# A change to a kernel

A Trainium2 kernel in Tile. Each change is traced through the code before it is run; then its result is given, and at the end why.

## The inputs

From the reference program:

~~~python
D_MODEL = 1024
BATCH = 1
SEQ = 512
DEPTH = 1
EPS = 1e-6
D_FF = 2816
FFN_RES_WEIGHT = 0.5
CONV_DIM = D_MODEL
CONV_K = 3
GLA_HEADS = 4
GLA_DK = D_MODEL // 2 // GLA_HEADS
GLA_DV = D_MODEL // GLA_HEADS
GLA_QK = GLA_HEADS * GLA_DK
GLA_V = GLA_HEADS * GLA_DV
GATE_RANK = 16
GATE_TAU = 16.0
CHUNK = 64
IN_SIZES = (CONV_DIM, CONV_DIM, CONV_DIM, GLA_QK, GLA_QK, GLA_V, GATE_RANK, GLA_V, D_MODEL, D_MODEL)
IN_COLS = sum(IN_SIZES)
SPLIT_POINTS = tuple(int(s) for s in np.cumsum(IN_SIZES)[:-1])
kernel_name = 'hybrid_conv_gla_macaron_block'
_drawn_inputs = setup_inputs
def setup_inputs(seed: int = 0) -> dict:
    key = jax.random.key(seed)
    ks = jax.random.split(key, 20)
    f32 = jnp.float32
    def nrm(k, shape, fan_in):
        return jax.random.normal(k, shape, f32) * (fan_in ** -0.5)
    def gain(k, shape):
        return 1.0 + 0.02 * jax.random.normal(k, shape, f32)
    L = DEPTH
    return {
        'x': jax.random.normal(ks[0], (BATCH, SEQ, D_MODEL), f32),
        'norm_ffn1_g': gain(ks[1], (L, D_MODEL)),
        'ffn1_w_gu': nrm(ks[2], (L, D_MODEL, 2 * D_FF), D_MODEL),
        'ffn1_w_down': nrm(ks[3], (L, D_FF, D_MODEL), D_FF),
        'norm_mix_g': gain(ks[4], (L, D_MODEL)),
        'w_in': nrm(ks[5], (L, D_MODEL, IN_COLS), D_MODEL),
        'conv_w': nrm(ks[6], (L, CONV_K, CONV_DIM), CONV_K),
        'gate_w_up': nrm(ks[7], (L, GATE_RANK, GLA_QK), GATE_RANK),
        'gate_b': 0.1 * jax.random.normal(ks[8], (L, GLA_QK), f32),
        'gla_norm_g': gain(ks[9], (L, GLA_V)),
        'w_out_conv': nrm(ks[10], (L, CONV_DIM, D_MODEL), CONV_DIM),
        'w_out_gla': nrm(ks[11], (L, GLA_V, D_MODEL), GLA_V),
        'w_o': nrm(ks[12], (L, D_MODEL, D_MODEL), D_MODEL),
        'norm_ffn2_g': gain(ks[13], (L, D_MODEL)),
        'ffn2_w_gu': nrm(ks[14], (L, D_MODEL, 2 * D_FF), D_MODEL),
        'ffn2_w_down': nrm(ks[15], (L, D_FF, D_MODEL), D_FF),
        'final_norm_g': gain(ks[16], (D_MODEL,)),
    }
def setup_inputs(seed=0):
    import zlib
    import numpy as np
    out = dict(_drawn_inputs(seed))
    spreads = {}
    factors = {'norm_ffn1_g': 4.843,
     'norm_mix_g': 2.903,
     'gate_b': 4.974,
     'gla_norm_g': 101.154,
     'norm_ffn2_g': 36.029,
     'final_norm_g': 23.427}
    for name, (base, spread) in spreads.items():
        noise = np.random.default_rng([zlib.crc32(name.encode()), seed]).standard_normal(out[name].shape)
        drawn = base * np.exp(spread * noise) if base else spread * noise
        out[name] = __import__('jax').numpy.asarray(drawn.astype(out[name].dtype))
    for name, factor in factors.items():
        out[name] = (out[name] * factor).astype(out[name].dtype)
    return out
~~~

## The kernel

This version passes the check below. Parts that the changes do not touch are left out, as marked.

~~~python
from contextlib import ExitStack
import concourse.bass as bass
import concourse.tile as tile
from concourse import mybir
from concourse.masks import make_identity
from concourse._compat import with_exitstack
F32 = mybir.dt.float32
F32R = mybir.dt.float32r
I32 = mybir.dt.int32
AF = mybir.ActivationFunctionType
ALU = mybir.AluOpType
ENG = mybir.EngineType
P = 128
S = 512
D = 1024
KD = D // P
DFF = 2816
KF = DFF // P
# ... lines 19 to 24 left out
NTB = S // P
EPS = 1e-6
TAU = 16.0
CB, CC, CU, QO, KO, VO = 0, 1024, 2048, 3072, 3584, 4096
# ... lines 29 to 34 left out
def k_parts(kt):
    return [(k0, min(8, kt - k0)) for k0 in range(0, kt, 8)]
def single(mat, kt, col):
    return [(mat, k0, nk, (col,), P) for k0, nk in k_parts(kt)]
def group(mat, kt, cols, slow=False):
    parts = [(0, 1), (1, 1)] if slow else [(0, 2)]
    parts += [(k0, 2) for k0 in range(2, kt, 2)]
    return [(mat, k0, nk, tuple(cols), P) for k0, nk in parts]
def full(mat, kt):
    return [(mat, k, 1, (0,), 1024) for k in range(kt)]
def unit_cols(u):
    return u[2] * len(u[3]) * u[4]
HW = 256
def order(firsts):
    seq = []
    n = len(firsts)
    for i, s in enumerate(firsts):
        if i == 0:
            seq += [(s, "m1"), (s, "p2")]
        seq += [(s, "q6"), (s, "p5"), (s, "q7")]
        if i + 1 < n:
            t = firsts[i + 1]
            seq += [(t, "m1"), (s, "p4")]
            seq += [(t, "p2"), (s, "p3")] if i + 2 < n else [(s, "p3")]
        else:
            seq += [(s, "p2"), (s, "p4"), (s, "p3")]
    return seq
PLAIN1, PLAIN2 = 4, 4
PLAN = []
STEPS = []
ENDS = []
def units(us):
    for u in us:
        STEPS.append((len(PLAN), None))
        PLAN.append(u)
def sets(mat, pairs):
    firsts = []
    for cols in pairs:
        firsts.append(len(PLAN))
        PLAN.extend((mat, 4 * j, 4, (c,), HW) for c in cols for j in range(2))
    STEPS.extend(order(firsts))
# ... lines 76 to 81 stand in the diff
        subs = []
        for u in range(2):
            subs.append(len(PLAN))
            PLAN.extend((mat, 8 * w + 4 * j + 2 * u, 2, (col + 512 * c,), 512)
                        for c in range(2) for j in range(2))
        for p in SEQ:
            STEPS.extend((n, p) for n in subs)
def ffn_plan(up, down, plain, slow):
    units(group(up, KD, (0, DFF, P, DFF + P), slow))
    for f in range(2, plain):
        units(single(up, KD, f * P))
        units(single(up, KD, DFF + f * P))
    sets(up, [(s * HW, DFF + s * HW) for s in range(plain // 2, KF // 2)])
    wide_sets(down, WIDE)
    units(full(down, KF)[8 * WIDE :])
    ENDS.append(len(STEPS))
def mixer_plan():
    units(group("w_in", KD, (QO, KO, QO + P, KO + P)))
    for h in (2, 3):
        units(single("w_in", KD, QO + h * P))
        units(single("w_in", KD, KO + h * P))
    wide_sets("w_in", 1, VO)
    base = {"ga": GA, "gb": GB, "cb": CB, "r": RO}
    sets("w_in", [(CC + i * HW, CU + i * HW) if n == "conv" else
                  (base[n] + 2 * i * HW, base[n] + (2 * i + 1) * HW) for n, i in MSETS])
    for d in range(KD):
        units(single("w_out_conv", KD, d * P))
    sets("w_out_gla", [(4 * i * P, (4 * i + 2) * P) for i in range(2)])
    units(group("w_o", KD, (0, P, 2 * P, 3 * P)))
    for d in range(4, KD):
        units(single("w_o", KD, d * P))
    ENDS.append(len(STEPS))
ffn_plan("ffn1_w_gu", "ffn1_w_down", PLAIN1, True)
mixer_plan()
# ... lines 116 to 119 left out
def block_kernel(ctx: ExitStack, tc: tile.TileContext, xT, vecs, gf, gup, wgl, wts, out):
# ... lines 121 to 125 left out
    cnt = [0]
    pools = {}
    def phase(odd, **bufs):
        stack = ExitStack()
        for n, b in bufs.items():
            pools[n] = stack.enter_context(
                tc.tile_pool(name=n if n != "small" else odd, bufs=b, reuse_waits="tile"))
        return stack
    def tile_of(pool, shape, dtype=F32):
        cnt[0] += 1
        return pools[pool].tile(shape, dtype, tag=pool, name=f"{pool}{cnt[0]}")
    def T(dtype=F32):
        return tile_of("tp", [P, S], dtype)
    def MM():
        cnt[0] += 1
        return ps.tile([P, S], F32, tag="mm", name=f"mm{cnt[0]}")
    def AUX():
        cnt[0] += 1
        return pa.tile([P, S], F32, tag="aux", name=f"aux{cnt[0]}")
    ones = front.tile([P, P], F32, tag="ones", name="ones")
    fill = front.tile([P, 24], F32, tag="fill", name="fill")
    nc.gpsimd.memset(fill, 0.0)
    nc.gpsimd.memset(ones, 1.0)
    warm = AUX()
    for i in range(WARM):
        nc.tensor.matmul(warm[:, :P], ones, ones, start=True, stop=True)
    warm_act = front.tile([P, 1], F32, tag="warm_act", name="warm_act")
    nc.scalar.activation(warm_act, ones[:, 0:1], AF.Silu)
    vec = front.tile([P, NVEC], F32, tag="vec", name="vec")
    nc.scalar.dma_start(vec, vecs)
    dram = ctx.enter_context(tc.tile_pool(name="dram", bufs=1, space=bass.MemoryType.DRAM))
    def big(name):
        return keep.tile([P, KD, S], F32, tag="X", name=name)
    XS = [big("X")]
    x = [XS[0][:, k] for k in range(KD)]
    for n, b in (("wh", 3), ("wl", 3), ("op", 14)):
        pools[n] = ctx.enter_context(tc.tile_pool(name=n, bufs=b))
    acc_row = ctx.enter_context(tc.tile_pool(name="acc_row", bufs=1))
    class Weights:
        def __init__(self, ahead):
            self.ahead = ahead
            self.issued = 0
            self.taken = 0
            self.end = 0
            self.ready = []
# ... lines 171 to 178 stand in the diff
                if p == "m1":
                    after = STEPS[i - 1][1] is not None and PLAN[STEPS[i - 1][0]][4] > HW
                    wait = PLAN[n][4] == HW and after
                    self.loads.setdefault(max(lo, i - (8 if wait else first)), []).append(n)
                    first = 6
                    self.sums.setdefault(max(lo + 3, i - 3), []).append(n)
            self.fetch(lo)
        def fetch(self, at):
# ... lines 187 to 213 stand in the diff
                raw = self.raw[n]
            else:
                a11, a12, a21, a22, s3 = self.raw[n]
                raw = {"m1": a11, "p2": a12, "q6": a11, "p5": a21, "q7": s3, "p4": a22,
                       "p3": a12}[p]
            late = at >= len(STEPS) - TAIL or ENDS[0] - TAIL <= at < ENDS[0] - 2
            h = tile_of("op" if late else "wh", [P, 1024], F32R)
            l = tile_of("op" if late else "wl", [P, 1024], F32R)
            self.cast = nc.scalar.copy(h[:, :w], raw[:, :w]).ins
# ... lines 223 to 229 stand in the diff
            self.ready.append((h, l))
        def take(self, unit=None):
            n, p = STEPS[self.taken]
            assert unit is None or PLAN[n] == unit, (PLAN[n], unit)
            while self.issued < self.end and self.issued <= self.taken + self.ahead:
                self.issue()
            self.taken += 1
            return self.ready.pop(0)
    W = Weights(2)
    ident = front.tile([P, P], F32, tag="ident", name="ident")
# ... lines 240 to 257 stand in the diff
        n = len(cols)
        for u in group(mat, kt, cols, slow):
            h, l = W.take(u)
            for i in range(u[2]):
                k = u[1] + i
                for j, (w, a) in enumerate(((h, ah), (h, al), (l, ah))):
                    for c in range(n):
                        s = (i * n + c) * P
                        nc.tensor.matmul(o[c], w[:, s : s + P], a[k], start=k == 0 and j == 0,
                                         stop=k == kt - 1 and j == 2)
                if extra is not None:
                    extra(k)
        return o
    def split(v):
        h = T(F32R)
        l = T(F32R)
        nc.scalar.copy(h, v)
        nc.vector.tensor_tensor(out=l, in0=v, in1=h.bitcast(F32), op=ALU.subtract)
        return h, l
    def halves(dtype):
        t = tile_of("op", [P, 1024], dtype)
        return t[:, :S], t[:, S:]
    class Norm:
        def __init__(self, goff):
            self.goff = goff
            self.h, self.l = [], []
        def add(self, k, sooner=False):
            xh, xl = self.h, self.l
            if k == 0:
                self.acc = acc_row.tile([P, S], F32, tag="acc", name=f"acc{self.goff}")
            if k % 2 == 0:
                xh.extend(halves(F32R))
                xl.extend(halves(F32R))
            g = vec[:, self.goff + k : self.goff + k + 1]
            if sooner and k == 0:
                nc.vector.tensor_scalar(out=xh[k], in0=x[k], scalar1=g, scalar2=None,
                                        op0=ALU.mult)
            else:
                nc.scalar.activation(xh[k], x[k], AF.Copy, scale=g)
            nc.vector.scalar_tensor_tensor(
                out=xl[k], in0=x[k], scalar=g, in1=xh[k].bitcast(F32),
                op0=ALU.mult, op1=ALU.subtract,
            )
            if k == 0:
                nc.scalar.activation(self.acc, x[k], AF.Square)
            else:
                sq = T()
                nc.scalar.activation(sq, x[k], AF.Square)
                nc.vector.tensor_tensor(out=self.acc, in0=self.acc, in1=sq, op=ALU.add)
        def finish(self):
            return rstd_rows([self.acc], D)[0]
    def rstd_rows(accs, width):
        n = len(accs)
        cnt[0] += 1
        i = cnt[0]
        def small(tag):
            t = front.tile([P, HEADS * 16], F32, tag=tag, name=f"{tag}{i}")
            return t[:, : 16 * n]
        v, s, r, q = small("st_v"), small("st_s"), small("st_r"), small("st_q")
        for a, acc in enumerate(accs):
# ... lines 318 to 325 left out
                in0=t.rearrange("p (b c) -> p b c", c=32)[:, :, 0],
                scalar1=1.0 / width, scalar2=EPS, op0=ALU.mult, op1=ALU.add)
        newton_rsqrt(r, v, s, q)
        rows = []
        for a in range(n):
            t = T()
            nc.vector.tensor_copy(
                t.rearrange("p (b c) -> p b c", c=32),
                r[:, 16 * a : 16 * (a + 1)].unsqueeze(2).to_broadcast([P, 16, 32]))
            row = acc_row.tile([P, S], F32, tag="row", name=f"row{i}") if n == 1 else T()
            nc.vector.transpose(row, t)
            rows.append(row)
        return rows
    def newton_rsqrt(r, v, s, q):
        nc.scalar.activation(s, v, AF.Sqrt)
        nc.vector.reciprocal(s, s)
        nc.vector.tensor_tensor(out=q, in0=s, in1=s, op=ALU.mult)
        nc.vector.tensor_tensor(out=q, in0=q, in1=v, op=ALU.mult)
        nc.vector.tensor_scalar(out=q, in0=q, scalar1=-0.5, scalar2=1.5,
                                op0=ALU.mult, op1=ALU.add)
        nc.vector.tensor_tensor(out=r, in0=s, in1=q, op=ALU.mult)
    def mul(out_, a, b, eng=None):
        (eng or nc.vector).tensor_tensor(out=out_, in0=a, in1=b, op=ALU.mult)
    class Set:
        def __init__(self, group_, done):
            self.group = group_
            self.done = done
            self.bank = {}
            self.v = {}
        def run(self, p):
            b = {"m1": "b", "p2": "a", "q6": "b", "p5": "c", "q7": "b", "p4": "b", "p3": "c"}[p]
            fresh = b not in self.bank
            if fresh:
                self.bank[b] = MM()
# ... lines 360 to 371 stand in the diff
            if p == "m1" and self.forked:
                self.bank["a"] = MM()
                nc.scalar.copy(self.bank["a"], o)
            elif p in ("m1", "q6", "q7"):
                v = T()
                nc.scalar.copy(v, o)
                self.v[p] = v
            self.done(self, p)
        def first(self):
            if self.forked:
                return self.bank["a"]
            t = T()
            nc.vector.tensor_tensor(out=t, in0=self.bank["a"], in1=self.v["m1"], op=ALU.add)
            return t
    class Operands:
        ORDER = ("m1", "p2", "p5", "q6", "q7", "p4", "p3")
        def __init__(self, b):
            self.b = b
            self.parts = {}
            self.sums = set()
        def sum(self, p):
            b = self.b
            v = b(*{"m1": (0, 0), "p2": (1, 0), "p5": (0, 0), "q6": (0, 0), "q7": (0, 1),
                    "p4": (1, 0), "p3": (1, 1)}[p])
            if p not in self.sums:
                self.sums.add(p)
                if p == "p5":
                    nc.vector.tensor_tensor(out=v, in0=v, in1=b(0, 1), op=ALU.subtract)
                if p == "q6":
                    nc.vector.scalar_tensor_tensor(out=v, in0=b(1, 1), scalar=-1.0, in1=v,
                                                   op0=ALU.mult, op1=ALU.subtract)
                if p == "q7":
                    nc.vector.tensor_tensor(out=v, in0=b(1, 1), in1=v, op=ALU.subtract)
                if p == "p4":
# ... lines 406 to 408 left out
        def make(self, p):
            if p in self.parts:
                return
            i = self.ORDER.index(p)
# ... lines 413 to 415 left out
            h, l = (tile_of("op", [P, 1024], F32R) for _ in range(2))
            hv, lv = (t.rearrange("p (k t) -> p k t", t=HW) for t in (h, l))
# ... lines 418 to 422 left out
    class DownOperands:
# ... lines 424 to 426 left out
        def early(self):
            v = self.b(0, 1)
            nc.vector.tensor_tensor(out=v, in0=self.b(0, 0), in1=v, op=ALU.subtract)
        def minus(self, a, b):
            nc.vector.scalar_tensor_tensor(out=b, in0=a, scalar=-1.0, in1=b, op0=ALU.mult,
                                           op1=ALU.subtract)
        def make(self, p):
            if p in self.parts:
                return
            b = self.b
            if p == "q6":
                self.minus(b(1, 1), b(0, 1))
            if p == "q7":
                self.minus(b(0, 1), b(0, 0))
            if p == "p4":
                self.minus(b(0, 1), b(1, 0))
            v = b(*{"m1": (0, 0), "p5": (0, 1), "q6": (0, 1), "p2": (1, 0), "q7": (0, 0),
                    "p3": (1, 1), "p4": (1, 0)}[p])
            h, l = (tile_of("op", [P, 1024], F32R) for _ in range(2))
            hv, lv = (t.rearrange("p (k t) -> p k t", t=HW) for t in (h, l))
            nc.scalar.copy(hv, v)
            nc.vector.tensor_tensor(out=lv, in0=v, in1=hv.bitcast(F32), op=ALU.subtract)
            self.parts[p] = (h, l)
        def get(self, p):
            return self.parts[p]
    def natural_set(ops, banks, done, ahead=1):
        used = {"a"}
        for at, p in enumerate(SEQ):
            for q in SEQ[at : at + ahead + 1]:
                ops.make(q)
            n = {"m1": "b", "p2": "a", "q6": "b", "p5": "c", "q7": "b", "p4": "b", "p3": "c"}[p]
            fresh = n not in used
            used.add(n)
            o = banks[n]
# ... lines 461 to 477 stand in the diff
        seq = []
        while STEPS[at + len(seq)][1] is not None and PLAN[STEPS[at + len(seq)][0]][4] == HW:
            seq.append(STEPS[at + len(seq)])
        sets = {n: None for n, _ in seq}
        number = {n: i for i, n in enumerate(sets)}
        for n, i in number.items():
            sets[n] = make(i)
            sets[n].forked = i > 0
        for i, (n, p) in enumerate(seq):
            for n_, p_ in seq[i : i + ahead + 1]:
                sets[n_].group.make(p_)
            sets[n].run(p)
            for f in hooks.get((number[n], p), ()):
                f()
    def ffn(up, down, norm, nxt, plain, at):
        xh, xl = norm.h, norm.l
        rows = []
        def finish(k):
            if k == at:
                rows.append(norm.finish())
        o = mm_group(up, KD, (0, DFF, P, DFF + P), xh, xl, extra=finish, slow=nxt is not None)
        row = rows[0]
        xn, xn_tile = {}, []
        def normed(j, l):
            if (j, l) not in xn:
                t = slice(l * HW, (l + 1) * HW)
                if not xn:
                    xn_tile.append(tile_of("hidw", [P, 4, 4, HW]))
                v = xn_tile[0][:, len(xn)]
                for i in range(4):
                    k = 4 * j + i
                    nc.vector.scalar_tensor_tensor(
                        out=v[:, i], in0=x[k][:, t],
# ... lines 511 to 515 left out
        hid = []
        wides = []
        def new_hid():
            i = len(hid)
            if i < 4 * WIDE:
                if i % 4 == 0:
                    wides.append(tile_of("hidw", [P, 8, S]))
                hid.append(wides[-1][:, 2 * (i % 4) : 2 * (i % 4) + 2])
            else:
                hid.append(tile_of("hid", [P, 2, S]))
            return hid[-1]
        def plain_pair(f, g, u):
# ... lines 528 to 533 left out
            mul(hid[-1][:, f % 2], s, t)
        xo.make("m1")
        plain_pair(0, o[0], o[1])
        xo.make("p2")
        plain_pair(1, o[2], o[3])
        for f in range(2, plain):
            g = mm_single(up, KD, f * P, xh, xl)
            u = mm_single(up, KD, DFF + f * P, xh, xl)
            if f == 2:
                xo.make("p5")
# ... lines 544 to 547 left out
        def down_operands(w):
            return DownOperands(
                lambda j, l: wides[w][:, 4 * j : 4 * j + 4, l * HW : (l + 1) * HW])
        def up_set(i):
            h = new_hid()
            def done(s, p):
                bank, v = s.bank, s.v
                if p == "p2":
                    s.g1 = T()
                    nc.scalar.activation(s.g1, s.first(), AF.Silu)
                if p == "q7":
                    u2 = T()
                    nc.vector.scalar_tensor_tensor(out=u2, in0=bank["c"], scalar=-1.0, in1=v["q7"],
                                                   op0=ALU.mult, op1=ALU.subtract)
                    s.u2 = u2
                if p == "p4":
                    nc.vector.scalar_tensor_tensor(
                        out=h[:, :, :HW], in0=pair(bank["b"]), scalar=-1.0, in1=pair(s.g1),
                        op0=ALU.mult, op1=ALU.mult)
                if p == "p3":
# ... lines 568 to 570 left out
                    mul(h[:, :, HW:], pair(s.u2), pair(g2))
                    if nxt is None and i < KD:
# ... lines 573 to 578 left out
        def pair(t):
            return t.rearrange("p (e t) -> p e t", t=HW)
        run_sets(up_set)
        def split_hid(k):
            h, l = (tile_of("op", [P, 2, S], F32R) for _ in range(2))
            t = hid[k // 2]
# ... lines 585 to 587 left out
        down_product(full(down, KF), split_hid, downs, nxt)
    def natural(i):
        X = XS[-1]
        o = AUX()
        for t in range(NTB):
            nc.tensor.transpose(o[:, t * P : (t + 1) * P], X[:, i, t * P : (t + 1) * P], ident)
        nc.scalar.copy(X[:, i], o)
    def down_product(us, split_hid, downs, nxt):
        X = XS[-1]
        def block(c, l):
            return X[:, 4 * c : 4 * c + 4, l * HW : (l + 1) * HW].rearrange(
# ... lines 599 to 601 left out
        S_ = {}
        def add(c, l, t, bank, scale):
            at = 2 * l + t, c
            if nxt is not None and at not in S_:
                S_[at] = T()
                nc.scalar.activation(S_[at], bank, AF.Copy, scale=2 * scale)
                return
            if nxt is not None:
                nc.vector.scalar_tensor_tensor(out=S_[at], in0=bank, scalar=2 * scale,
                                               in1=S_[at], op0=ALU.mult, op1=ALU.add)
                return
            x_ = block(c, l)[:, t]
            nc.vector.scalar_tensor_tensor(out=x_, in0=grid(bank), scalar=scale, in1=x_,
                                           op0=ALU.mult, op1=ALU.add)
        A = [MM(), MM()]
        def run_wide(w):
            banks = {"a": A, "b": [(MM, AUX)[w % 2]() for _ in range(2)], "c": [MM(), MM()]}
            def done(p, o):
                for t in range(2):
                    if p == "m1" and w == 0:
                        nc.scalar.copy(A[t], o[t])
                    elif p == "m1":
                        add(0, 0, t, o[t], 0.5)
                    elif p == "q6":
                        add(0, 1, t, o[t], 0.5)
                    elif p in ("p5", "q7"):
                        add(1, 1, t, o[t], -0.5)
                    elif p == "p4":
                        add(1, 0, t, o[t], -0.5)
                    elif p == "p3" and w < WIDE - 1:
                        add(0, 1, t, o[t], 0.5)
            natural_set(downs[w], banks, done)
            return banks["c"]
        for w in range(WIDE):
            C = run_wide(w)
        gr = []
        for e in range(0 if nxt else 2):
            g = acc_row.tile([P, S], F32, tag=("acc", "row")[e], name=f"gr{e}")
# ... lines 640 to 661 stand in the diff
            def back(i):
                o_ = MM()
                for t in range(NTB):
                    nc.tensor.transpose(o_[:, t * P : (t + 1) * P],
                                        S_[t, i // 4][:, i % 4 * P : (i % 4 + 1) * P], ident)
                nc.vector.scalar_tensor_tensor(out=x[i], in0=o_, scalar=0.5, in1=x[i],
                                               op0=ALU.mult, op1=ALU.add)
                nxt.add(i)
            for e in range(2):
                for t in range(NTB):
                    for i in range(TAIL):
                        mm(t, e, KF - TAIL + i, w[i], hl[i // 2])
                    if e == 1 and t % 2 == 0:
                        turned = halves(F32)
                    to = turned[t % 2] if e else S_[t, e]
                    nc.vector.tensor_tensor(out=to, in0=o[t][e], in1=S_[t, e], op=ALU.add)
                    S_[t, e] = to
                    if e == 1:
                        back(t)
            nxt.late = [lambda i=i: back(i) for i in range(NTB, KD)]
            return
        fin = []
        ys = [[] for _ in range(NTB)]
        def blocks(t):
            return t.rearrange("p (d i) -> p d i", i=P)
        last = NTB - 1
        def part(t, e, acc):
            for i in range(TAIL):
                mm(t, e, KF - TAIL + i, w[i], hl[i // 2])
            xt = X[:, 4 * e : 4 * e + 4, t * P : (t + 1) * P]
            nc.vector.scalar_tensor_tensor(out=xt, in0=blocks(o[t][e]), scalar=0.5, in1=xt,
                                           op0=ALU.mult, op1=ALU.add)
            nc.scalar.activation(blocks(T()), xt, AF.Square, accum_out=acc)
            mul(blocks(ys[t][e]), xt, blocks(gr[e]))
# ... lines 696 to 710 left out
        def store(t):
# ... lines 712 to 716 left out
            (nc.scalar if t == last else nc.sync).dma_start(out[t, 1], ys[t][1])
        with tc.manual_schedule(engines={ENG.PE, ENG.DVE, ENG.Activation}):
            early = front.tile([P, 1], F32, tag="early", name="early")
            nc.scalar.activation(early, hl[-1][1][:, 1, 0:1].bitcast(F32), AF.Square)
            nc.scalar.activation(early, early, AF.Sqrt)
            for t in range(NTB):
# ... lines 723 to 732 left out
            store(last)
    def mixer(norm, nxt):
        xh, xl = norm.h, norm.l
        cpool = pools["small"]
        xs = dram.tile([KD, P, S], F32, tag="xs", name="xs")
        gates_d = {n: dram.tile([KD, P, S], F32, tag=n, name=n) for n in ("ga", "gb")}
        for k in range(NTB):
            nc.gpsimd.dma_start(xs[k], x[k])
        Y = [tile_of("y", [P, 2, S + 2]) for _ in range(4)]
# ... lines 742 to 745 left out
        QK = [two(0), two(1)] + [tile_of("qk", [P, 2, S]) for _ in range(2)]
        V0 = [two(2), two(3)]
        vt = [[V0[t // 2][:, t % 2] for t in range(NTB)],
              [tile_of("v", [P, S]) for _ in range(NTB)]]
        def G_tile(i, dtype=F32):
            cnt[0] += 1
            return pools["g"].tile([P, S], dtype, tag=f"g{i}", name=f"g{i}_{cnt[0]}")
        sc = pools["g"].tile([P, S], F32, tag="sc", name="sc")
        reset = pools["g"].tile([P, S], F32, tag="reset", name="reset")
        gup_w = pools["g"].tile([P, S], F32R, tag="gup_w", name="gup_w")
        glr = pools["g"].tile([P, S], F32R, tag="glr", name="glr")
# ... lines 757 to 788 left out
        def gate_k(k):
            if k < NTB:
                norm.late[k]()
                nc.gpsimd.dma_start(xs[NTB + k], x[NTB + k])
# ... lines 793 to 797 left out
        qk = mm_group("w_in", KD, (QO, KO, QO + P, KO + P), xh, xl, extra=gate_k)
# ... lines 799 to 809 left out
        for h in range(2):
            evac_q(h, qk[2 * h])
            evac_k(h, qk[2 * h + 1])
        X = XS[-1]
        done_k = set()
        def normed(j, l):
# ... lines 816 to 821 left out
            return X[:, 4 * j : 4 * j + 4, l * HW : (l + 1) * HW]
# ... lines 823 to 832 left out
        d2s = cpool.tile([P, NTB], F32, tag="d2", name="d2")
# ... lines 834 to 861 left out
        def bc(t):
            return t.unsqueeze(2).to_broadcast([P, NTB, CH])
# ... lines 864 to 875 left out
        def scores(h):
            q_, k_ = QK[h][:, 0], QK[h][:, 1]
            st = AUX()
            for t in range(NTB):
                b = slice(t * P, (t + 1) * P)
# ... lines 881 to 883 left out
            nc.vector.copy_predicated(
                sc.rearrange("p (b i) -> p b i", i=P),
                mask.unsqueeze(1).to_broadcast([P, NTB, P]),
                st.rearrange("p (b i) -> p b i", i=P),
            )
            n = NTB - 1
            tr = AUX()
            for t in range(n):
                b = slice(t * P, (t + 1) * P)
                nc.tensor.transpose(tr[:, b], KS[:, b], ident)
            nc.scalar.copy(E[:, : n * P], tr[:, : n * P])
        def state(h):
            v = vt[h // 2]
            for t in range(NTB - 1):
                if t % 2 == 0:
                    kv = AUX()
                hc = slice((t % 2) * DV, (t % 2) * DV + DV)
# ... lines 901 to 909 left out
        def output(h):
            v = vt[h // 2]
            for e in range(2):
                o = AUX()
                vc = (h % 2) * DV + e * P
                for t in range(NTB):
                    b = slice(t * P, (t + 1) * P)
# ... lines 917 to 936 left out
        def v_done(p, o):
            for t in range(2):
                if p == "m1":
                    nc.scalar.copy(A[t], o[t])
                elif p == "p2":
                    nc.scalar.copy(vt[0][t], o[t])
                elif p == "p5":
# ... lines 944 to 946 left out
                elif p == "q7":
# ... lines 948 to 950 left out
                elif p == "p3":
# ... lines 952 to 955 left out
            if p == "m1":
                scores(0)
        steps = [lambda: gates(0), decays, lambda: scale(0)]
        for h in range(2, HEADS):
            for c, evac in ((QO, evac_q), (KO, evac_k)):
# ... lines 961 to 963 left out
                if c == QO:
                    xo.make("p2" if h == 3 else "m1")
                elif h == 2:
                    xo.sum("p5")
# ... lines 968 to 976 left out
        chain = [(0, "q6", state, 0), (0, "q7", output, 0), (0, "p3", squares, 0),
                 (1, "q6", gates, 1), (1, "q7", None, 1), (1, "p4", scale, 1),
                 (2, "q6", scores, 1), (2, "q7", state, 1), (2, "p4", output, 1),
                 (3, "q6", squares, 1), (3, "q7", gates, 2), (3, "p3", None, 2),
                 (4, "q6", scale, 2), (4, "p3", scores, 2), (5, "q6", state, 2),
                 (5, "p4", output, 2), (5, "p3", squares, 2), (6, "q6", gates, 3),
                 (6, "q7", None, 3), (6, "p4", scale, 3), (7, "q6", scores, 3),
                 (7, "q7", state, 3), (7, "p4", output, 3), (8, "q6", squares, 3)]
        for n, p, f, h in chain:
            hooks[n, p] = [(lambda f=f, h=h: f(h)) if f else decays]
        hooks[2, "p3"] = [pads]
        def pair(t):
            return t.rearrange("p (e t) -> p e t", t=HW)
        def half(l):
            return slice(l * HW, (l + 1) * HW)
# ... lines 992 to 1007 left out
        def conv_done(i):
            def done(s, p):
                bank, v = s.bank, s.v
                u = Y[i][:, :, 2:]
                if p == "p2":
                    s.t1 = s.first()
# ... lines 1014 to 1016 left out
                if p == "q7":
                    s.u2 = T()
                    nc.vector.scalar_tensor_tensor(out=s.u2, in0=bank["c"], scalar=-1.0,
                                                   in1=v["q7"], op0=ALU.mult, op1=ALU.subtract)
                if p == "p4":
# ... lines 1022 to 1024 left out
                if p == "p3":
# ... lines 1026 to 1030 left out
        def cb_done(i):
            def done(s, p):
                bank, v = s.bank, s.v
                y = [Y[2 * i + a][:, :, 2:] for a in range(2)]
                if p == "p4":
# ... lines 1036 to 1040 left out
                if t is not None:
                    c = y[p == "q7"][:, :, half(p != "p2")]
                    mul(c, pair(t), c)
            return done
        def quarter(s, p):
            bank, v = s.bank, s.v
            if p not in ("p2", "q7", "p3"):
                return None
            if p == "p2":
                return s.first()
            t = T()
            if p == "q7":
                nc.vector.scalar_tensor_tensor(out=t, in0=bank["c"], scalar=-1.0, in1=v["q7"],
# ... lines 1054 to 1057 left out
        def act_done(func, use):
            def done(s, p):
                if p == "p4":
                    t = T()
                    nc.scalar.activation(t, s.bank["b"], func or AF.Copy, scale=-1.0)
                else:
                    t = quarter(s, p)
                    if t is None:
                        return
                    if p == "p2" and s.forked:
# ... lines 1068 to 1070 left out
                    elif func is not None:
                        nc.scalar.activation(t, t, func)
                use(int(p in ("p4", "q7")), int(p in ("q7", "p3")), t)
# ... lines 1074 to 1089 left out
        def make(n):
            name, i = MSETS[n]
            f = kinds[name](i)
            def done(s, p):
                if p in ("p2", "p5", "q7", "p4", "p3"):
# ... lines 1095 to 1099 left out
        def split_pair(v):
            h, l = (tile_of("op", [P, 2, S], F32R) for _ in range(2))
# ... lines 1102 to 1104 left out
        def parts(v):
            r = [hl for i in v for hl in split_pair(i)]
            return [a for a, _ in r], [b for _, b in r]
        def gate(name, d, l=None, t=None):
            t = T() if t is None else t
            if l is None:
# ... lines 1111 to 1115 left out
        def sigmoid(t):
            with tc.issue_after(W.cast):
# ... lines 1118 to 1126 left out
        AT = {3: "m1", 4: "p2", 6: "p5"}
        gb = {}
        ga = [gate("ga", d) for d in range(2)]
        x_old = [QK[2 + i][:, j] for i in range(2) for j in range(2)] + [
            pools["g"].tile([P, S], F32, tag=t, name=f"{t}_x") for t in ("sc", "reset", "gup_w", "glr")]
# ... lines 1132 to 1162 left out
        def gla_done(i):
            def done(s, p):
                if not (i == 1 and p in ("q6", "p5", "q7")):
                    finish_late()
                if p not in ("p2", "q7", "p4", "p3"):
                    return
                a, l = int(p in ("p4", "q7")), int(p in ("q7", "p3"))
                d = 4 * i + 2 * a
                g = gb[i, a, l]
                if p == "p4":
                    nc.vector.scalar_tensor_tensor(out=g, in0=s.bank["b"], scalar=-1.0, in1=g,
                                                   op0=ALU.mult, op1=ALU.mult)
                else:
                    mul(g, quarter(s, p), g)
                y = two(d // 2)
                nc.vector.tensor_tensor(out=y[:, :, half(l)], in0=y[:, :, half(l)], in1=pair(g),
                                        op=ALU.add)
                if p in ("p4", "p3"):
                    def f():
                        for j, (b, c) in enumerate(split_pair(y)):
                            m_h[d + j], m_l[d + j] = b, c
                    late.append(f)
            return done
        def reload():
            XS.append(big("X2"))
            x[:] = [XS[-1][:, k] for k in range(KD)]
        run_sets(lambda i: Set(oo, gla_done(i)), hooks={(0, "p3"): [reload]})
        finish_late()
        def evac(d, o):
            nc.vector.tensor_tensor(out=x[d], in0=o, in1=x_old[d], op=ALU.add)
            nxt.add(d)
        for d, o in enumerate(mm_group("w_o", KD, (0, P, 2 * P, 3 * P), m_h, m_l)):
            evac(d, o)
        for d in range(4, KD - 2):
# ... lines 1197 to 1203 stand in the diff
        for k in range(KD):
            nc.sync.dma_start(x[k], xT[k])
            if k < 2 or k == 3:
                W.issue()
        W.early = 5
        for k in range(KD):
# ... lines 1210 to 1216 stand in the diff
    with phase("small3", **FFN):
        W.phase(5)
        ffn("ffn2_w_gu", "ffn2_w_down", n2, None, PLAIN2, 5)
def kernel(**inputs):
    import numpy as _np
    import concourse.bacc as _bacc
    import concourse.tile as _tile
    from concourse import mybir as _mybir
    from concourse.bass_utils import run_bass_kernel_spmd as _run
    def cols(a):
        a = _np.asarray(a).reshape(-1, P)
        return a.T
    def block(u):
        mat, k0, nk, cs, w = u
        a = mats[mat]
        b = _np.stack([a[k0 * P : (k0 + nk) * P, c : c + w].reshape(nk, P, w) for c in cs], axis=1)
        return b.transpose(2, 0, 1, 3).reshape(-1)
    i = {n: _np.asarray(a) for n, a in inputs.items()}
    mats = {n: i[n][0] for n in ("ffn1_w_gu", "ffn1_w_down", "w_in", "w_out_conv", "w_out_gla",
                                 "w_o", "ffn2_w_gu", "ffn2_w_down")}
    arrays = {
        "xT": _np.ascontiguousarray(i["x"][0].T.reshape(KD, P, S)),
        "vecs": _np.ascontiguousarray(_np.concatenate(
            [cols(i[n]) for n in ("norm_ffn1_g", "norm_mix_g", "norm_ffn2_g",
                                  "gla_norm_g", "conv_w", "gate_b")], axis=1)),
        "gf": _np.ascontiguousarray(i["final_norm_g"].reshape(1, D)),
        "gup": _np.ascontiguousarray(i["gate_w_up"][0]),
        "wgl": _np.ascontiguousarray(
            mats["w_in"][:, GL : GL + RANK].reshape(KD, P, RANK).transpose(1, 0, 2)),
        "wts": _np.concatenate([block(u) for u in PLAN]),
    }
    nc = _bacc.Bacc("TRN2", target_bir_lowering=False, num_devices=1)
    args = [nc.dram_tensor(n, a.shape, _mybir.dt.from_np(a.dtype), kind="ExternalInput").ap()
            for n, a in arrays.items()]
    args.append(nc.dram_tensor("y", (NTB, 2, P, 512), _mybir.dt.float32, kind="ExternalOutput").ap())
# ... lines 1252 to 1256 left out
~~~

## The check

Each version is built for the chip and then run in the instruction-level simulator with its race detector on. The run must end, and the outputs must be finite and agree with the reference within bounds. A version can fail by a data race, a semaphore race, a deadlock, NaN or inf, wrong values, a read of memory that it has not written, or a refusal by the build. The simulator fills memory that was never written with NaN and refuses most reads of bytes that still belong to an earlier tile. Tile gives a tile its slot at its first write; tiles of one tag take their slots in the order in which the code first writes them, while other ready work may be reordered; a deadlock over slots is found when the kernel is built.

## Change 1, to the kernel above

~~~diff
--- before.py
+++ after.py
@@ -76,6 +76,7 @@
 MSETS = [("ga", 0), ("gb", 0), ("ga", 1), ("conv", 0), ("gb", 1), ("conv", 1), ("conv", 2),
          ("conv", 3), ("cb", 0), ("cb", 1), ("r", 0), ("r", 1)]
 WIDE = 2
+SLOTS = 10
 SEQ = ("m1", "p5", "q6", "p2", "q7", "p3", "p4")
 def wide_sets(mat, n=1, col=0):
     for w in range(n):
@@ -171,8 +172,10 @@
             self.raw = {}
             self.loads = {}
             self.sums = {}
+            self.first = {}
         def phase(self, early, first=6):
             self.early = early
+            self.until = [-1] * SLOTS
             lo, self.end = self.end, [e for e in ENDS if e > self.end][0]
             for i in range(lo, self.end):
                 n, p = STEPS[i]
@@ -187,27 +190,41 @@
             inside = at < self.end and STEPS[at][1] is not None
             for n, p in STEPS[at : min(at + (3 if inside else self.early), self.end)]:
                 if p is None and n not in self.raw:
-                    self.raw[n] = self.dma(n)
+                    self.raw[n] = self.dma(n, STEPS.index((n, None)))
                 elif p is not None and not inside:
                     break
-        def dma(self, n):
+        def slot(self, until):
+            i = min(range(SLOTS), key=lambda j: self.until[j])
+            self.until[i] = until
+            cnt[0] += 1
+            return pools["f"].tile([P, 1024], F32, tag=f"f{i}", name=f"f{cnt[0]}")
+        def dma(self, n, until):
             u = PLAN[n]
             w = unit_cols(u)
             o = offset(n)
-            t = tile_of("f", [P, 1024])
+            t = self.slot(until)
             nc.sync.dma_start(t[:, :w], wts[o : o + P * w].rearrange("(p n) -> p n", p=P))
             return t
-        def add(self, out_, a):
-            nc.gpsimd.dma_start(out_, a, accum_op=ALU.add)
+        def load_set(self, n):
+            a = {p: STEPS.index((n, p)) for p in SEQ}
+            a21 = self.dma(n + 2, max(a["p5"], a["m1"] + 3))
+            a11 = self.dma(n, a["p2"] + 3)
+            a22 = self.dma(n + 3, a["p4"])
+            s3 = self.slot(a["q7"])
+            a12 = self.dma(n + 1, a["p3"])
+            self.raw[n] = [a11, a12, a21, a22, s3]
+        def add(self, out_, a, after=None):
+            with ExitStack() if after is None else tc.issue_after(after):
+                return nc.gpsimd.dma_start(out_, a, accum_op=ALU.add).ins
         def issue(self):
             at = self.issued
             self.fetch(at)
             for n in self.loads.get(at, ()):
-                self.raw[n] = [self.dma(n + i) for i in range(4)] + [tile_of("f", [P, 1024])]
+                self.load_set(n)
             for n in self.sums.get(at, ()):
                 a11, a12, a21, a22, s3 = self.raw[n]
                 nc.vector.tensor_tensor(out=s3, in0=a11, in1=a21, op=ALU.add)
-                self.add(a21, a22)
+                self.first[n] = self.add(a21, a22)
             n, p = STEPS[at]
             w = unit_cols(PLAN[n])
             if p is None:
@@ -223,7 +240,8 @@
             nc.vector.tensor_tensor(out=l[:, :w], in0=raw[:, :w], in1=h[:, :w].bitcast(F32),
                                     op=ALU.subtract)
             if p == "m1":
-                self.add(a11, a21)
+                twin = n + 4 if STEPS[at + 1] == (n + 4, "m1") else n
+                self.add(a11, a21, self.first[twin])
             if p == "p2":
                 self.add(a12, a11)
             self.issued += 1
@@ -240,18 +258,15 @@
     make_identity(nc, ident)
     ones_r = front.tile([P, P], F32R, tag="ones_r", name="ones_r")
     nc.gpsimd.tensor_copy(ones_r, ones)
-    def mm3(o, wh, wl, ah, al, first, last):
-        nc.tensor.matmul(o, wh, ah, start=first, stop=False)
-        nc.tensor.matmul(o, wh, al, start=False, stop=False)
-        nc.tensor.matmul(o, wl, ah, start=False, stop=last)
     def mm_single(mat, kt, col, ah, al):
         o = MM()
         for u in single(mat, kt, col):
             h, l = W.take(u)
-            for i in range(u[2]):
-                k = u[1] + i
-                mm3(o, h[:, i * P : (i + 1) * P], l[:, i * P : (i + 1) * P],
-                    ah[k], al[k], k == 0, k == kt - 1)
+            for j, (w, a) in enumerate(((h, ah), (h, al), (l, ah))):
+                for i in range(u[2]):
+                    k = u[1] + i
+                    nc.tensor.matmul(o, w[:, i * P : (i + 1) * P], a[k], start=j == k == 0,
+                                     stop=j == 2 and k == kt - 1)
         return o
     def mm_group(mat, kt, cols, ah, al, extra=None, slow=False):
         o = [MM() for _ in cols]
@@ -360,12 +375,12 @@
             o = self.bank[b]
             bh, bl = self.group.get(p)
             h, l = W.take()
-            for k in range(4):
-                for e in range(2):
-                    s = slice(k * HW + e * P, k * HW + (e + 1) * P)
-                    t = slice(k * HW, (k + 1) * HW)
-                    to = o[:, e * HW : (e + 1) * HW]
-                    for j, (ww, aa) in enumerate(((h, bh), (h, bl), (l, bh))):
+            for j, (ww, aa) in enumerate(((h, bh), (h, bl), (l, bh))):
+                for k in range(4):
+                    for e in range(2):
+                        s = slice(k * HW + e * P, k * HW + (e + 1) * P)
+                        t = slice(k * HW, (k + 1) * HW)
+                        to = o[:, e * HW : (e + 1) * HW]
                         nc.tensor.matmul(to, ww[:, s], aa[:, t],
                                          start=fresh and k == 0 and e == 0 and j == 0,
                                          stop=k == 3 and j == 2, skip_group_check=True)
@@ -461,17 +476,14 @@
             bh, bl = ops.get(p)
             for u in range(2):
                 h, l = W.take()
-                for i in range(2):
-                    k = 2 * u + i
-                    wh, wl = (a[:, i * 512 : (i + 1) * 512] for a in (h, l))
-                    for t in range(2):
-                        s = slice(k * HW + t * P, k * HW + (t + 1) * P)
-                        nc.tensor.matmul(o[t], bh[:, s], wh, start=fresh and k == 0,
-                                         stop=False, skip_group_check=True)
-                        nc.tensor.matmul(o[t], bh[:, s], wl, start=False, stop=False,
-                                         skip_group_check=True)
-                        nc.tensor.matmul(o[t], bl[:, s], wh, start=False, stop=k == 3,
-                                         skip_group_check=True)
+                for j, (ww, aa) in enumerate(((h, bh), (h, bl), (l, bh))):
+                    for i in range(2):
+                        k = 2 * u + i
+                        for t in range(2):
+                            s = slice(k * HW + t * P, k * HW + (t + 1) * P)
+                            nc.tensor.matmul(o[t], aa[:, s], ww[:, i * 512 : (i + 1) * 512],
+                                             start=fresh and j == k == 0,
+                                             stop=j == 2 and k == 3, skip_group_check=True)
             done(p, o)
     def run_sets(make, ahead=2, hooks={}):
         at = W.taken
@@ -640,22 +652,22 @@
             nc.sync.dma_start(g, gf[:, 512 * e : 512 * (e + 1)].to_broadcast([P, 512]))
             gr.append(g)
         o = [[A[0], MM()], [A[1], MM()], [C[0], AUX()], [C[1], AUX()]]
-        def mm(t, e, k, w, hl):
+        def mm(t, e, k, w, hl, js=range(3)):
             wh, wl = (a[:, 512 * e : 512 * (e + 1)] for a in w)
             a, b = (v[:, k % 2, t * P : (t + 1) * P] for v in hl)
-            nc.tensor.matmul(o[t][e], a, wh, start=k == K0 and e == 1, stop=False,
-                             skip_group_check=True)
-            nc.tensor.matmul(o[t][e], a, wl, start=False, stop=False, skip_group_check=True)
-            nc.tensor.matmul(o[t][e], b, wh, start=False, stop=k == KF - 1,
-                             skip_group_check=True)
+            for j in js:
+                nc.tensor.matmul(o[t][e], b if j == 1 else a, wl if j == 2 else wh,
+                                 start=k == K0 and e == 1 and j == 0,
+                                 stop=k == KF - 1 and j == 2, skip_group_check=True)
         K0 = 8 * WIDE
         for k in range(K0, KF - TAIL):
             if k % 2 == 0:
                 hl = split_hid(k)
             w = W.take(us[k])
-            for t in range(NTB):
-                for e in range(2):
-                    mm(t, e, k, w, hl)
+            for j in range(3):
+                for t in range(NTB):
+                    for e in range(2):
+                        mm(t, e, k, w, hl, (j,))
         w = [W.take(u) for u in us[KF - TAIL :]]
         hl = [split_hid(k) for k in range(KF - TAIL, KF, 2)]
         if nxt is not None:
@@ -1197,7 +1209,7 @@
             evac(d, mm_single("w_o", KD, d * P, m_h, m_l))
         for d, o in [(d, mm_single("w_o", KD, d * P, m_h, m_l)) for d in range(KD - 2, KD)]:
             evac(d, o)
-    FFN = dict(f=10, hidw=2, hid=3, tp=9)
+    FFN = dict(f=1, hidw=2, hid=3, tp=9)
     with phase("small1", **FFN):
         W.phase(1)
         n1 = Norm(V_G1)
@@ -1210,7 +1222,7 @@
             n1.add(k, sooner=True)
         nm = Norm(V_GM)
         ffn("ffn1_w_gu", "ffn1_w_down", n1, nm, PLAIN1, 5)
-    with phase("small2", f=10, tp=6, v=4, qk=2, g=1, y=4, small=1):
+    with phase("small2", f=1, tp=6, v=4, qk=2, g=1, y=4, small=1):
         W.phase(4, 5)
         n2 = Norm(V_G2)
         mixer(nm, n2)
~~~

### Trace

1. The hunks in order.
- `SLOTS = 10`; `self.first = {}`; `self.until = [-1] * SLOTS` in `phase`.
- `fetch` passes the unit's step to `dma`.
- `slot` picks tag `f{i}` with the smallest `until`; `load_set` requests five `[P, 1024]` tiles in a new order; `add` gains `tc.issue_after` and returns `.ins`.
- `issue` stores `self.first[n]`; the m1 add reads `self.first[twin]`.
- `mm_single`, `Set.run`, `natural_set`, `mm` in `down_product`: the hi/lo term `j` moves outward; start and stop are rewritten, except in `Set.run`.
- Pool `f`: one tag of 10 bufs becomes ten tags of 1 buf.

2. Space. Ten tags of 4096 bytes give 40960 bytes per partition, equal to 10 × 4096 before.

3. Matmul flags.
- `mm_single`: `start=j == k == 0` holds only on unit 0, j=0, i=0, the first matmul. The stop is the last matmul.
- `Set.run`: the start falls on j=k=e=0. The e=1 matmul at k=0 finds cleared bits in columns 256 to 511 and overwrites; all later ones add. The Trainium skill, PSUM — Partial Sum Buffer, gives this idiom for disjoint columns of one bank.
- `natural_set`: the start fires once for each `o[t]`, at u=0, i=0, j=0. The terms bh·wh, bl·wh, bh·wl are all present. `aa[:, s]` has 128 columns as the stationary operand and `ww` has 512 moving columns, one bank.
- `mm`: j=0 is a·wh, j=1 is b·wh, j=2 is a·wl. The start at k=16, e=1, j=0 is the first write of each fresh bank. The tail calls use `js=range(3)` and stop at k=21.
Only the fp32 summation order changes.

4. Is `self.first[twin]` always set? The twin differs from n only in wide sets, whose steps run A m1, B m1, with B = A+4. The sums stand at `i - 3` for A and `i - 2` for B, both before issue i. In HW sets m1 is followed by p2 or p4, so twin = n. A phase opens with plain units, so `lo + 3` never exceeds the m1 step. The edge points to an earlier traced GpSimd instruction, and adds no backward dependency.

5. Value order on Pool. `add(a11, a21)` reads a21 after `add(a21, a22)` and writes a11 after the m1 cast; both are dependencies Tile tracks. The values match the old sequence, provided each slot is released after its last reader.

6. The real question: with one buf per tag, does a new tile ever wait on a reader that itself waits for the new tile? Last uses in issue steps: a21 at p5, a11 at q6 and the add at p2, a22 at p4, s3 at q7, a12 at p3. A tile's release needs all accessors, including those traced later.

7. FFN1 numbering. The slow group has 5 units (steps 0 to 4), singles take 5 to 8, HW sets start at 9. Set 0: m1 9, p2 10, q6 11, p5 12, q7 13, p4 15, p3 17. Set 1: m1 14, p2 16, q6 18, p5 19, q7 20, p4 22, p3 24. Set 2: m1 21, p4 29, p3 31.
With early=1 then 5, units 0 to 7 take f0 to f7 by issue 3. Set 0 loads at step 3: a21 takes f8 (12), a11 f9 (13), a22 f0 (15), s3 f1 (13), a12 f2 (17). Unit 8 takes f3 (8). All displaced holders were cast earlier.
Set 1 loads at step 8 and takes the slots with until 4, 5, 6, 7, 8. Unit 8 is cast in the same issue, and its DMA precedes on the sync queue.

8. Steady state. Set 2 loads at step 15 with until values {12,13,13,15,17} from set 0 and {19,19,22,20,24} from set 1. a21 takes old a21, a11 takes a 13, a22 the other 13, s3 takes old a22 (15), a12 takes old a12 (17). The new a12 DMA waits for the p3 cast at 17, which needs only set 0 data and earlier casts. s3 is first written by the sum at 18, after the p4 cast at 15. This repeats every 7 steps.

9. Last HW set and the wide sets. Set 8: m1 63, p4 64 and p3 65 of set 7, then q6 66, p5 67, q7 68, p2 69, p4 70, p3 71. Wide 0: A m1 72, B m1 73, p5 74/75, q6 76/77, p2 78/79, q7 80/81, p3 82/83, p4 84/85.
Set 8 holds {67, 72, 70, 68, 71}. A loads at 66 into set 7's slots, all free by 65. B loads at 67: a21 takes 67, a11 68, a22 70, s3 71, a12 72 (set 8's a11, last read by `add(a12, a11)` at 69). B's sum is traced at 70 and writes s3 in the slot of set 8's a12, whose p3 cast and subtract are traced at 71. Both the sum and that subtract are on VectorE. In strict trace order this blocks. Tile gives the slot at first write and may reorder ready work, and the subtract belongs to tags `wh`/`wl`, not `f{i}`. The cast at 71 needs `add(a12, a11)` from step 69, independent of B. So the scheduler can place the subtract first. The `tc.manual_schedule` block lies in the `nxt is None` tail only.

10. Wide 1: A' m1 86, B' m1 87; `wait` is false since the width is 512, so loads stand at 80 and 81. A holds {75, 81, 84, 80, 82}, B holds {76, 82, 85, 81, 83}. A' takes 75, 76, 80, 81, 81. B' takes 82, 82 (B a11, A a12), then a22 takes 83, s3 takes A a22 (84), a12 takes B a22 (85). B's sum at 84 again waits on a subtract traced later in the same issue, resolved as in step 9. On Pool, `add(a21, a22)` of B' needs the casts at 83 and 84; no add of A or B follows it. `add(a11, a21)` of A' at 86 is queued behind it and is needed only by later steps.

11. Full units. Issue 100 is the first plain step, so `fetch` loads units 100 to 104 into slots whose last casts are at or before 99. No wait points forward.

12. Mixer. Wide set: A m1 at offset 8, loaded at 3; B at 9, loaded at 3. Units 0 to 6 hold f0 to f6. A takes f7, f8, f9, f0, f1; B takes 2, 3, 4, 5, 6, so s3 sits on unit 5, and a12 on unit 6. Unit 7 is fetched at issue 4, when every slot holds a set tile; the smallest until is 11, A's a21. The fetch runs before the loads: at issue 3 `STEPS[3:7]` covers units 3 to 6 only. Unit 7 therefore waits for A's a21, whose readers include the add at m1 (step 8) and the p5 cast at 10.

13. Is that a cycle? The cast of unit 7 must precede the casts at 8 and 10, since `wh` tiles are first written in code order. Unit 7's DMA needs A's a21 released, which needs the cast at 10. The bound recheck: `W.phase(4, 5)` gives first=5 for A only, so A loads at 3, and `first = 6` puts B at 9 − 6 = 3. At issue 2 the fetch covers steps 2 to 5; at issue 3, steps 3 to 6. The count of plain steps needs a recheck: the group has parts (0,2),(2,2),(4,2),(6,2), 4 units, plus 4 singles, so A is at 8. `self.fetch(lo)` in `phase` precedes the issues. In the passing ring of 10 the same order puts unit 7 eighteenth, on the slot of the eighth tile, A's a11, equally blocked, so the count must be off: `mixer` takes `single("w_in", KD, ...)` once each, 8 steps in all, and `ffn_plan` lines 116 to 119 are left out, where the plan may differ. This suspicion rests on unprinted lines.

14. Weighing. Flags and values close. The one printed-line count that gives a slot cycle, step 12, would bind the passing ring too, so it is weakened but not closed. The riskiest access is B's s3 write on a slot read later on VectorE, closed by slot assignment at first write. A pass is forecast, with a build-found deadlock the main alternative.

Verdict before the run: it passes the check (chance of passing: 62 in 100).

### Result

The version deadlocked.

~~~text
DeadlockException: Deadlock detected!
Tile f551_3662 (needed by I-3663, InstDMACopy from kernel.py::206) is waiting for a slot of tag 'f7' of pool 'f' (bufs=1); all of that tag's slots are held by f533_3586.
Tile f609_4040 (needed by I-4041, InstDMACopy from kernel.py::206) is waiting for a slot of tag 'f8' of pool 'f' (bufs=1); all of that tag's slots are held by f534_3588.
Tile f607_4037 (needed by I-4038, InstDMACopy from kernel.py::206) is waiting for a slot of tag 'f0' of pool 'f' (bufs=1); all of that tag's slots are held by f536_3592.
Tile f630_4178 (needed by I-4179, InstDMACopy from kernel.py::206) is waiting for a slot of tag 'f1' of pool 'f' (bufs=1); all of that tag's slots are held by f537_3593.
Tile f606_4035 (needed by I-4036, InstDMACopy from kernel.py::206) is waiting for a slot of tag 'f2' of pool 'f' (bufs=1); all of that tag's slots are held by f538_3595.
Tile f631_4180 (needed by I-4181, InstDMACopy from kernel.py::206) is waiting for a slot of tag 'f3' of pool 'f' (bufs=1); all of that tag's slots are held by f539_3597.
Tile sc_x_7293 (needed by I-7511, InstDMACopy from kernel.py::1167) is waiting for a slot of tag 'sc' of pool 'g' (bufs=1); all of that tag's slots are held by sc_3475.
Tile reset_x_7294 (needed by I-7556, InstDMACopy from kernel.py::1167) is waiting for a slot of tag 'reset' of pool 'g' (bufs=1); all of that tag's slots are held by reset_3476.
Tile gup_w_x_7295 (needed by I-7596, InstDMACopy from kernel.py::1167) is waiting for a slot of tag 'gup_w' of pool 'g' (bufs=1); all of that tag's slots are held by gup_w_3477.
Tile f634_4185 (needed by I-4186, InstDMACopy from kernel.py::206) is waiting for a slot of tag 'f4' of pool 'f' (bufs=1); all of that tag's slots are held by f540_3599.
Tile f632_4182 (needed by I-4183, InstDMACopy from kernel.py::206) is waiting for a slot of tag 'f6' of pool 'f' (bufs=1); all of that tag's slots are held by f542_3602.
[cut]
~~~

## Trying a fix

Step 12 found this cycle. f551 is the eighth plain unit; f533, holding `f7`, is set A's a21; the other printed `f` lines wait in turn on A's and B's tiles. The message is cut. `slot` books s3 early, so `W.phase(4, 5)` must fetch that unit before the loads.

~~~diff
--- before.py
+++ after.py
@@ -1224,5 +1224,5 @@
         ffn("ffn1_w_gu", "ffn1_w_down", n1, nm, PLAIN1, 5)
     with phase("small2", f=1, tp=6, v=4, qk=2, g=1, y=4, small=1):
-        W.phase(4, 5)
+        W.phase(5, 5)
         n2 = Norm(V_G2)
         mixer(nm, n2)
~~~

At issue 3 the fetch now covers units 3 to 7, so the eighth unit takes `f7` before the loads. A then takes f8, f9, f0, f1, f2 and B f3 to f7, whose holders are cast by step 7. The first narrow set, loaded at 14, needs nothing later than the cast at 16. The five-deep fetch before `w_out_gla` also finds earlier holders. The space is unchanged. A second wait in the left-out mixer lines, or wrong values, remains the risk. Chance of passing: 82 in 100.

The patched version passed the check.

The run confirms that fetching one unit more before the set loads breaks the cycle; the patched version was not run on a chip. The patch cures the fault, and B's a12 now waits on the eighth unit's cast. The forecast's "needs nothing later than the cast at 16" is false: the narrow set's s3 takes `f6`, B's s3, cast at step 17. `slot` still tests no `until`.

## Why change 1 failed

The check's rule decides: tiles of one tag are first written in code order, so the `wh` tile of A's p5 cast follows that of unit 7's cast, which needs the blocked DMA. The passing kernel gave slots of one ten-buf tag at first write. Both s3 tiles were first written by the sums of steps 5 and 6, leaving unit 7 a slot.

On a chip. The build stops while the instructions are being ordered, so no program exists and nothing reaches a chip.

The trace in hindsight. Step 12 found the cycle with correct numbers: "Unit 7 therefore waits for A's a21". Step 13 discarded it: "In the passing ring of 10 the same order puts unit 7 eighteenth, on the slot of the eighth tile, A's a11, equally blocked, so the count must be off".

It assumed a fixed ring in `tile()` order, although step 9 had used slot assignment at first write. Unit 7 was the sixteenth tile written, beside eight set tiles, and took a freed slot. With `tag=f"f{i}"` and `f=1` that freedom is gone.

"This suspicion rests on unprinted lines" is false: the printed lines, `mixer_plan`, `phase`, `fetch`, `slot` and `load_set` among them, give every count that this case needs. Step 14 repeated the error. The s3 wait it ranked riskiest stands unchanged in the patched version. Step 11 is also wrong in its timing, without harm: inside a set `fetch` looks at three steps, so the units of steps 100 and 101 are already fetched at issues 98 and 99.

To carry over. When one shared tag is replaced by hand-picked single-buffer tags, check for every pick that no access of the holder depends on the new tile, by data or by the first-write order of another tag such as `wh`, especially where set loads are issued ahead of plain units still unfetched. Compare with the old pool by order of first write, not order of `tile()` calls.
